# A change to a kernel

A Trainium2 kernel in Tile. Each change is traced through the code before it is run; then its result is given, and at the end why.

## The inputs

From the reference program:

~~~python
D_MODEL = 1024
BATCH = 1
SEQ = 256
DEPTH = 1
M_HEADS = 4
M_HEAD_DIM = 128
M_WIDTH = M_HEADS * M_HEAD_DIM
M_CONV = 4
M_CHUNK = 64
A_HEADS = 8
A_HEAD_DIM = 64
A_WIDTH = A_HEADS * A_HEAD_DIM
MOBA_BLOCK = 256
MOBA_TOPK = 3
Q_BLOCK = 64
ROPE_THETA = 10000.0
D_FF = ((8 * D_MODEL + 3 * 256 - 1) // (3 * 256)) * 256
N_MOD = 6
IN_SPLITS = (M_WIDTH, M_WIDTH, M_WIDTH, M_WIDTH, M_HEADS, M_HEADS, A_WIDTH, A_WIDTH, A_WIDTH, D_MODEL, D_MODEL)
D_IN = 4 * M_WIDTH + 2 * M_HEADS + 3 * A_WIDTH + 2 * D_MODEL
F_GATE_OFFSET = 4 * M_WIDTH + M_HEADS
RMS_EPS = 1e-6
POOL_WINDOWS = (2, 4, 8, 16)
N_POOL_GROUPS = len(POOL_WINDOWS)
POOL_GROUP_DIM = D_MODEL // 8
POOL_WIDTH = N_POOL_GROUPS * POOL_GROUP_DIM
SSD_WIDTH = D_MODEL
SSD_HEAD_DIM = 64
SSD_HEADS = SSD_WIDTH // SSD_HEAD_DIM
SSD_GROUPS = 2
HEADS_PER_GROUP = SSD_HEADS // SSD_GROUPS
SSD_STATE = 128
SSD_CONV = 4
SSD_CHUNK = 128
CONV_DIM = SSD_WIDTH + 2 * SSD_GROUPS * SSD_STATE
PEER_HEADS = 8
D_KEY = 256
def setup_inputs(seed=0):
    out = dict(first_inputs(seed))
    for name, value in second_inputs(seed + 1).items():
        if name != "x":
            out[name + "_2"] = value
    return out
def setup_inputs(seed=0):
    import zlib
    import numpy as np
    out = dict(_drawn_inputs(seed))
    spreads = {}
    factors = {'ada_b': 2.704,
     'norm1_g': 8.0,
     'norm2_g': 7.099,
     'conv_b': 64.0,
     'm_norm_g': 8.0,
     'norm_mix_2': 6.003,
     'norm_ffn_2': 22.064,
     'pool_b_2': 8.0,
     'pool_scale_2': 3.61,
     'conv_b_2': 21.836,
     'd_skip_2': 200.0,
     'ssd_norm_2': 36.118,
     'norm_final_2': 25.711}
    for name, (base, spread) in spreads.items():
        noise = np.random.default_rng([zlib.crc32(name.encode()), seed]).standard_normal(out[name].shape)
        drawn = base * np.exp(spread * noise) if base else spread * noise
        out[name] = jnp.asarray(drawn.astype(out[name].dtype))
    for name, factor in factors.items():
        out[name] = (out[name] * factor).astype(out[name].dtype)
    return out
~~~

## The kernel

This version passes the check below. Parts that the changes do not touch are left out, as marked.

~~~python
from contextlib import ExitStack
import numpy as np
import concourse.bass as bass
import concourse.tile as tile
from concourse import mybir
from concourse._compat import with_exitstack
F32 = mybir.dt.float32
F32R = mybir.dt.float32r
BF = mybir.dt.bfloat16
F16 = mybir.dt.float16
I32 = mybir.dt.int32
U32 = mybir.dt.uint32
AF = mybir.ActivationFunctionType
OP = mybir.AluOpType
AX = mybir.AxisListType
P = 128
T = 256
TE = T + 2
D = 1024
KD = 8
# ... lines 21 to 26 left out
PRM = [
    ("ab1", 48), ("ab2", 48), ("n1", 8), ("n2", 8), ("nf", 8), ("nmix", 8), ("nffn", 8), ("nfin", 8),
    ("ssdn", 8), ("bmq", 4), ("bmk", 4), ("bmo", 4), ("baq", 4), ("bak", 4), ("bga", 8), ("bgb", 8),
    ("cw1", 32), ("cb1", 8), ("mng", 4), ("cw2", 48), ("cb2", 12), ("poolb", 4), ("pools", 4), ("dsk", 8),
    ("bif", 1), ("dtb", 1), ("alog", 1),
]
PO = {}
_o = 0
for _n, _w in PRM:
    PO[_n] = (_o, _w)
# ... lines 37 to 43 stand in the diff
for _t, _l in enumerate((CST, CS1, CS3)):
    _o = 0
    for _n, _w in _l:
        CO[_n] = (_t, _o, _w)
        _o += _w
    NCST.append(_o)
# ... lines 50 to 52 left out
def two_block_kernel(ctx, tc, I, out, dbg=None):
    nc = tc.nc
    V, S, G, PE = nc.vector, nc.scalar, nc.gpsimd, nc.tensor
    const = ctx.enter_context(tc.tile_pool(name="const", bufs=1))
    ppool = ctx.enter_context(tc.tile_pool(name="pp", bufs=3, space=bass.MemoryType.PSUM))
    spool = ctx.enter_context(tc.tile_pool(name="sp", bufs=5, space=bass.MemoryType.PSUM))
    rawp = ctx.enter_context(tc.tile_pool(name="raw", bufs=4))
    hip = ctx.enter_context(tc.tile_pool(name="hi", bufs=3))
    lop = ctx.enter_context(tc.tile_pool(name="lo", bufs=3))
    hpool = ctx.enter_context(tc.tile_pool(name="hp", bufs=1))
# ... lines 63 to 69 stand in the diff
    def after(ins, prev):
        tc.add_manual_dep(ins.ins, prev.ins.name, mybir.DependencyInfo(
            mybir.DependencyClass.NoSync, mybir.DependencyReason.DATA), reason="issue order")
    def table(name):
        p = S.preload_act_table_set(name)
        for o in tab["ops"] or [tab["pre"]]:
# ... lines 76 to 82 left out
    def act(*a, **k):
        i = S.activation(*a, **k)
        after(i, tab["pre"])
        tab["ops"].append(i)
        return i
    def pp():
        return ppool.tile([P, 512], F32, name="pp")
    def sp():
        return spool.tile([P, 512], F32, name="sp")
    prm = const.tile([P, NPRM], F32, name="prm")
    cst = [const.tile([P, NCST[0]], F32, name="cst"), None, None]
    xT = const.tile([P, KD, T], F32, name="xT")
    hH = hpool.tile([P, KD, TE], F32R, name="hH")
    hL = hpool.tile([P, KD, TE], F32R, name="hL")
    cur["crow"] = crow = smallp.tile([P, D], F32, name="crow", bufs=1)
    mod = const.tile([P, 96], F32, name="mod")
    gs = const.tile([P, 4, KD], F32, name="gs")
# ... lines 100 to 107 stand in the diff
    eps = const.tile([P, 1], F32, name="eps")
    V.memset(eps, 1e-6)
    eps2 = const.tile([P, 1], F32, name="eps2")
    V.memset(eps2, 1e-12)
    def pc(n, i=0, w=1):
        o, _ = PO[n]
        return prm[:, o + i:o + i + w]
    def cs_(n):
        t, o, w = CO[n]
        return cst[t][:, o:o + w]
    ident = cs_("ident")
    V.memset(ones, 1.0)
    items = []
    def ada_list(w, ms, kind="g"):
        return [(kind[(i * KD + k) % len(kind)], I["ada%d" % w][m, k], (w, m, k)) for i, m in enumerate(ms) for k in range(KD)]
    def w_items(name, n, mix=(), lo=0):
        at = {}
        for j, a in enumerate(mix):
            at.setdefault(lo + (j * (n - lo)) // len(mix), []).append(a)
        for i in range(n):
# ... lines 128 to 152 stand in the diff
        upto, nw = pos + 1, 0
        while upto < len(items) and nw < LA:
            nw += items[upto][0] == "w"
            upto += 1
        while st["prep"] < min(upto, len(items)):
            i = st["prep"]
            kind, ap, info = items[i]
            if kind == "c":
                late.pop(0)()
            elif kind == "w":
                raw = rawt()
                dma(raw, ap)
# ... lines 165 to 174 stand in the diff
    def do_ada(kind, raw, info):
        w, m, k = info
        o = (w - 1) * 48 + m * 8 + k
        if kind == "d":
            V.scalar_tensor_tensor(raw, raw, 1.0, cur["crow"], OP.mult, OP.mult, accum_out=mod[:, o:o + 1])
        else:
            G.tensor_tensor(raw, raw, cur["crow"], OP.mult)
        def rest():
            if kind == "g":
                S.activation(raw, raw, AF.Copy, accum_out=mod[:, o:o + 1])
            if k == KD - 1 and (w, m) not in ((1, 0), (1, 1)):
                V.tensor_tensor(mod[:, o - 7:o + 1], mod[:, o - 7:o + 1], pc("ab%d" % w, m * 8, 8), OP.add)
        if kind == "d" or (w, m) == (1, 0):
            flush()
            rest()
        else:
            pending.append(rest)
# ... lines 192 to 195 left out
    def ada_run():
        while st["pos"] < len(items) and items[st["pos"]][0] != "w":
# ... lines 198 to 200 left out
            if items[i][0] != "c":
                do_ada(items[i][0], held.pop(i), items[i][2])
            st["pos"] += 1
    def nxt():
        flush()
        ada_run()
        i = st["pos"]
        prep(i)
        st["pos"] += 1
        return held.pop(i)
# ... lines 211 to 213 left out
    def mm3(ps, lh, ll, rh, rl, start, stop):
        PE.matmul(ps, lh, rh, start=start, stop=False)
        PE.matmul(ps, lh, rl, start=False, stop=False)
        PE.matmul(ps, ll, rh, start=False, stop=stop)
    cur["h"] = (hH, hL, T)
    def proj(ps):
        hi, lo = nxt()
        mH, mL, n = cur["h"]
        for k in range(KD):
            b = slice(k * P, (k + 1) * P)
            mm3(ps[:, :n], hi[:, b], lo[:, b], mH[:, k, :n], mL[:, k, :n], k == 0, k == KD - 1)
    gens = []
    def tick():
        if gens:
            try:
                next(gens[0])
            except StopIteration:
                gens.pop(0)
# ... lines 232 to 234 left out
    def rstd_of(ps, n, name, bias=None, pool=None):
        pool = pool or smallp
        l = pool.tile([P, T], F32, name="lnt", bufs=1)
        act(l, ps, AF.Ln, bias=eps if bias is None else bias, scale=1.0 / n)
        r = pool.tile([P, T], F32, name=name, bufs=1)
        act(r, l, AF.Exp, scale=-0.5)
# ... lines 241 to 243 left out
        PE.matmul(ps, ones, sq, start=(k == 0), stop=(k == n - 1))
    def square(src, scale=None):
        sq = smallp.tile([P, T], F32, name="sq", bufs=3)
# ... lines 247 to 269 left out
    def residual(emit, w, m, gi, wsh, msh, dH, dL, scale=None, plain=False, post=None):
# ... lines 271 to 276 left out
        for e in range(8):
# ... lines 278 to 280 left out
            src = ps[:, :T]
            if post is not None:
                src = smallp.tile([P, T], F32, name="mt", bufs=3)
                V.tensor_tensor(src, ps[:, :T], post, OP.mult)
            V.scalar_tensor_tensor(xT[:, e], src, mcol(w, m, e), xT[:, e], OP.mult, OP.add)
            S.activation(dH[:, e, :T], xT[:, e], AF.Copy, scale=g)
            V.scalar_tensor_tensor(dL[:, e, :T], xT[:, e], g, dH[:, e, :T].bitcast(F32), OP.mult, OP.subtract)
            sq = square(xT[:, e], None if scale is None else scale[:, e:e + 1])
            if e == 0:
                V.tensor_copy(acc, sq)
            elif e < 7:
                V.tensor_tensor(acc, acc, sq, OP.add)
            else:
                PE.matmul(o_[:, :T], ones, acc, start=True, stop=False)
                PE.matmul(o_[:, :T], ones, sq, start=False, stop=True)
            if plain:
                sq = square(xT[:, e])
                if e == 0:
                    V.tensor_copy(accp, sq)
                else:
                    V.tensor_tensor(accp, accp, sq, OP.add)
        cur["h"] = (dH, dL, TE)
        return o_, accp
    silu_set()
    for j in range(2):
        cps = sp()
        PE.matmul(cps, ones[0:1], craw[0:1, j * 512:(j + 1) * 512], start=True, stop=True)
        act(crow[:, j * 512:(j + 1) * 512], cps, AF.Silu)
    def load_bias_row(dst, ap):
        dma(dst, bass.AP(tensor=ap.tensor, offset=ap.offset, ap=[[0, P], [1, D]]))
    def late2():
# ... lines 312 to 319 stand in the diff
        bv = q1.tile([P, D], F32, name="bv")
        wif = q1.tile([P, KD, 64], F32, name="wif")
        def late1():
            dma(cst[0], I["cst0"])
            pa = I["pos"]
# ... lines 325 to 331 stand in the diff
        sx = q1.tile([P, 512], F32, name="sx", tag="rt")
        for k in range(4):
            src = xT[:, 2 * k:2 * k + 2].rearrange("p a b -> p (a b)")
            if k == 0:
# ... lines 336 to 375 stand in the diff
        fp = q1.tile([4, T], F32, name="fp")
        S.activation(li, gp[0:4, :T], AF.Identity, bias=pc("bif")[0:4])
        S.activation(fp, gp[32:36, :T], AF.Identity, bias=pc("bif")[32:36])
        grow = q1.tile([4, T], F32, name="grow")
        Mrow = q1.tile([4, T], F32, name="Mrow")
        thr = q1.tile([4, T], F32, name="thr")
# ... lines 382 to 385 left out
        act(t4, t4, AF.Exp, scale=-1.0)
        act(l4, t4, AF.Ln, bias=1.0)
        V.scalar_tensor_tensor(l4, fp, 0.0, l4, OP.min, OP.subtract)
        o4 = q1.tile([4, T], F32, name="o4")
        V.memset(o4, 1.0)
        V.tensor_tensor_scan(Frow, o4, l4, 0.0, OP.mult, OP.add)
        V.tensor_tensor(grow, li, Frow, OP.subtract)
        V.tensor_tensor_scan(Mrow, grow, grow, 0.0, OP.max, OP.max)
        V.tensor_tensor(t4, Frow, Mrow, OP.add)
        silu_set()
        trig = q1.tile([P, 4, T], F32, name="trig", tag="ro")
        ang = trig[:, 0]
        V.tensor_copy(ang, posr)
        V.tensor_scalar(ang, ang, cs_("invf"), None, op0=OP.mult)
        kk = trig[:, 1]
        V.tensor_scalar(kk, ang, 1.0 / TWO_PI, MAGIC, op0=OP.mult, op1=OP.add)
        k2 = trig[:, 2]
        V.tensor_scalar(k2, kk, MAGIC, None, op0=OP.subtract)
# ... lines 404 to 416 left out
        act(cos_t, aab, AF.Sin, scale=-1.0, bias=cs_("half_pi"))
        zp = [q1.tile([P, 3 + T], F32, name="zp%d" % i) for i in range(4)]
        for z in zp:
            G.memset(z[:, 0:3], 0.0)
        qk = q1.tile([P, 8, T], F32, name="qk")
        def conv(z, wn, wi, acc, eng=V):
            eng.tensor_scalar(acc, z[:, 0:T], pc(wn, wi * 4), 0.0, op0=OP.mult, op1=OP.add)
            for j in range(1, 4):
                V.scalar_tensor_tensor(acc, z[:, j:j + T], pc(wn, wi * 4 + j), acc, OP.mult, OP.add)
        for i in range(8):
            z = zp[i % 4]
            S.activation(z[:, 3:], accs[i // 2][:, (i % 2) * T:(i % 2 + 1) * T], AF.Identity,
                         bias=pc("bmq" if i < 4 else "bmk", i % 4))
            acc = w1.tile([P, T], F32, name="acc")
            conv(z, "cw1", i, acc)
            act(qk[:, i], acc, AF.Silu, bias=pc("cb1", i))
        for i in range(4):
            S.activation(smo[:, i], accs[4 + i // 2][:, (i % 2) * T:(i % 2 + 1) * T], AF.Identity, bias=pc("bmo", i))
        def vproj(dst, bo):
            pss = [pp(), pp()]
            for s in range(4):
                hi, lo = nxt()
                for kq in range(2):
                    k = 2 * s + kq
                    b = slice(kq * 512, kq * 512 + 512)
                    for th in range(2):
                        tb = slice(th * P, th * P + P)
                        mm3(pss[th], hH[:, k, tb], hL[:, k, tb], hi[:, b], lo[:, b], k == 0, k == KD - 1)
# ... lines 445 to 452 stand in the diff
            gcp = sp()
            for sb in range(2):
                PE.matmul(gcp[:, sb * 4:sb * 4 + 4], grow[:, sb * P:(sb + 1) * P], ident[0:4, 0:4], start=True, stop=True)
            gcol = q1.tile([P, 2, 4], F32, name="gcol")
            V.tensor_copy(gcol, gcp[:, :8].rearrange("p (s h) -> p s h", s=2))
            E = q1.tile([P, 4, 384], F32, name="E")
            sel4 = cs_("sel4")
            for hp in range(2):
                mb = sp()
                for j in range(2):
                    h = 2 * hp + j
                    PE.matmul(mb[:, j * T:(j + 1) * T], sel4[0:4, h * P:(h + 1) * P], Mrow, start=True, stop=True)
                for j in range(2):
                    h = 2 * hp + j
                    V.scalar_tensor_tensor(E[:, h, 0:T], mb[:, j * T:(j + 1) * T], gcol[:, 0, h:h + 1], cs_("mA"),
                                           OP.subtract, OP.max)
                    V.scalar_tensor_tensor(E[:, h, T:384], mb[:, j * T + P:(j + 1) * T], gcol[:, 1, h:h + 1],
                                           cs_("mA")[:, :P], OP.subtract, OP.max)
                act(E[:, 2 * hp:2 * hp + 2], E[:, 2 * hp:2 * hp + 2], AF.Exp, scale=-1.0)
                yield
            for h in range(4):
                ss = sp()
# ... lines 475 to 480 left out
            act(thr, t4, AF.Exp, scale=-1.0)
# ... lines 482 to 492 left out
            for hp in range(2):
                nm = sp()
                for j in range(2):
                    h = 2 * hp + j
                    PE.matmul(nm[:, j * T:(j + 1) * T], vm[:, 0, h * P:(h + 1) * P], E[:, h, 0:T], start=True, stop=False)
                    PE.matmul(nm[:, j * T + P:(j + 1) * T], vm[:, 1, h * P:(h + 1) * P], E[:, h, T:], start=False, stop=True)
                nps.append(nm)
            yield
            yield
            selr = cs_("selr")
            for hp in range(2):
                rb = sp()
                for j in range(2):
                    h = 2 * hp + j
                    PE.matmul(rb[:, j * T:(j + 1) * T], selr[:, h * P:(h + 1) * P], rd, start=True, stop=True)
                rs = w1.tile([P, 512], F32, name="rs", bufs=3)
                S.activation(rs, rb, AF.Copy)
                V.tensor_tensor(hm[:, 2 * hp:2 * hp + 2].rearrange("p a b -> p (a b)"), nps[hp], rs, OP.mult)
                yield
            for hp in range(2):
                hv = hm[:, 2 * hp:2 * hp + 2].rearrange("p a b -> p (a b)")
                sq = w1.tile([P, 512], F32, name="sq5", tag="rs", bufs=3)
                S.activation(sq, hv, AF.Square)
                ms = sp()
                PE.matmul(ms, ones, sq, start=True, stop=True)
                ln = w1.tile([P, 512], F32, name="ln5", tag="rs", bufs=3)
                act(ln, ms, AF.Ln, scale=1.0 / P, bias=eps)
                act(ln, ln, AF.Exp, scale=-0.5)
                V.tensor_tensor(hv, hv, ln, OP.mult)
# ... lines 522 to 545 stand in the diff
        ya = q1.tile([P, 2, 4, T], F32R, name="ya", tag="qk")
        yaH, yaL = ya[:, 0], ya[:, 1]
        identb = q1.tile([P, P], BF, name="identb")
        V.tensor_copy(identb, ident)
        trib = q1.tile([P, P], BF, name="trib")
        V.tensor_copy(trib, cs_("tri"))
        def moba():
            P1 = q1.tile([P, 8, T], F32, name="P1", tag="rin")
            P0 = q1.tile([P, 8, P], F32, name="P0", tag="rt")
            nm = q1.tile([P, 16], F32, name="nm")
            sm = q1.tile([P, 16], F32, name="sm")
            for tt in (1, 0):
                ns = (tt + 1) * P
# ... lines 559 to 575 stand in the diff
                    if r % 2:
                        yield
            rc = q1.tile([P, 16], F32, name="rc")
            V.reciprocal(rc, sm)
# ... lines 580 to 593 stand in the diff
                for j in range(2):
                    h = 2 * hp + j
                    tp = sp()
                    PE.transpose(tp[:, 0:P], P0[:, h], ident)
                    PE.transpose(tp[:, P:T], P1[:, h, 0:P], ident)
                    PE.transpose(tp[:, T:384], P1[:, h, P:T], ident)
                    S.activation(ptile[:, j], tp[:, :384], AF.Copy)
                yield
                yp = sp()
                for j in range(2):
                    h = 2 * hp + j
                    PE.matmul(yp[64 * j:64 * j + 64, 0:T], va[:, 0, h * 64:h * 64 + 64], ptile[:, j, 0:T], start=True, stop=False)
                    PE.matmul(yp[64 * j:64 * j + 64, P:T], va[:, 1, h * 64:h * 64 + 64], ptile[:, j, T:], start=False, stop=True)
                S.activation(yaH[:, hp], yp[:, :T], AF.Copy)
                V.tensor_tensor(yaL[:, hp], yp[:, :T], yaH[:, hp].bitcast(F32), OP.subtract)
        gens.append(moba())
        sg = q1.tile([P, 8, 2, T], F32, name="sg")
        for ab in range(2):
            for i in range(8):
                ps = pp()
                proj(ps)
                S.activation(sg[:, i, ab], ps[:, :T], AF.Identity, bias=pc("bga" if ab == 0 else "bgb", i))
                tick()
        drain_gens()
        table("sigmoid_and_others")
        act(smo, smo, AF.Sigmoid)
        ada_run()
        act(crow, cur["c"], AF.Sigmoid)
        G.tensor_tensor(crow, crow, cur["c"], OP.mult)
        ymH = q1.tile([P, 4, T], F32R, name="ymH", tag="vm")
        ymL = q1.tile([P, 4, T], F32R, name="ymL", tag="E")
        for h in range(4):
            V.scalar_tensor_tensor(hm[:, h], hm[:, h], pc("mng", h), smo[:, h], OP.mult, OP.mult)
            S.activation(ymH[:, h], hm[:, h], AF.Copy)
            V.tensor_tensor(ymL[:, h], hm[:, h], ymH[:, h].bitcast(F32), OP.subtract)
        act(sg, sg, AF.Sigmoid)
        mgH = q1.tile([P, 8, T], F32R, name="mgH", tag="rin")
        mgL = q1.tile([P, 8, T], F32R, name="mgL", tag="ro")
# ... lines 632 to 634 left out
        for e in range(8):
            ps = pp()
            hi, lo = nxt()
# ... lines 638 to 648 left out
        act(nfe, nfe, AF.Exp, scale=0.5)
# ... lines 650 to 653 left out
        o2, _ = residual(lambda ps, e: proj(ps), 1, 2, 1, 1, 3, hH, hL)
        r2 = rstd_of(o2[:, :T], D, "rstd")
    silu_set()
    with ExitStack() as p2:
# ... lines 658 to 689 left out
        def down(ps, e):
            for f in range(NF):
# ... lines 692 to 694 left out
                hi, lo = cur["s"]
# ... lines 696 to 708 left out
    with ExitStack() as p3:
        q3 = p3.enter_context(tc.tile_pool(name="q3", bufs=1))
# ... lines 711 to 740 left out
        S.activation(dt, dt, AF.Identity, bias=dc)
        S.activation(ea, dt, AF.Abs)
        act(ea, ea, AF.Exp, scale=-1.0)
        act(ea, ea, AF.Ln, bias=1.0)
# ... lines 745 to 750 left out
        cols = q3.tile([P, 2, 2, 16], F32, name="cols")
# ... lines 752 to 757 left out
        identb = q3.tile([P, P], BF, name="identb")
        V.tensor_copy(identb, ident)
        trib = q3.tile([P, P], BF, name="trib")
        V.tensor_copy(trib, cs_("mB"))
        yv = q3.tile([P, 8, T], F32, name="yv")
        M = q3.tile([P, 16, 384], F32, name="M")
# ... lines 764 to 780 left out
        for a, src in enumerate((dt, Arow)):
            for sb in range(2):
                c0 = (a * 2 + sb) * 16
# ... lines 784 to 790 left out
        for i in (8, 9, 10, 11):
# ... lines 792 to 794 left out
            for h in range(4 * i - 32, 4 * i - 28):
                ab = sp()
# ... lines 797 to 836 left out
        def poolg(i):
# ... lines 838 to 840 left out
            for lv in range(i + 1):
                s_ = w3.tile([P, 16 + T], F32, name="win%d" % lv)
                lo_ = (2 << lv) - 1
# ... lines 844 to 869 left out
        for i in range(8):
# ... lines 871 to 875 left out
            sq = square(yv[:, i])
# ... lines 877 to 887 left out
        srt = w3.tile([P, T], F32, name="srt", bufs=1)
        act(srt, cur["lnt"], AF.Exp, scale=0.5)
        for i in range(4):
            G.tensor_tensor(pv[:, i], pv[:, i], srt, OP.mult)
            S.activation(mixP[:, i, 0], pv[:, i], AF.Copy)
            V.tensor_tensor(mixP[:, i, 1], pv[:, i], mixP[:, i, 0].bitcast(F32), OP.subtract)
        ob = {}
        def out2(ps, e):
            if e == 0:
                ob["ps"] = [ps, pp(), pp()]
                cur["ob"] = {1: ob["ps"][1], 2: ob["ps"][2]}
# ... lines 899 to 904 left out
            for a, f in run:
                b = WO2.index((a, f))
                if b % 8 == 0:
                    cur["s"] = nxt()
                hi, lo = cur["s"]
                c = slice((b % 8) * P, (b % 8 + 1) * P)
                m_ = mixS[:, f] if f < 8 else mixP[:, f - 8]
                mm3(ob["ps"][a][:, :T], hi[:, c], lo[:, c], m_[:, 0], m_[:, 1], f == 0, f == 11)
        for k in range(KD):
            V.scalar_tensor_tensor(xT[:, k], xT[:, k], pc("nf", k), rstdf, OP.mult, OP.mult)
        ada_run()
        flush()
# ... lines 917 to 922 stand in the diff
    i2d = wp.tile([P, T, 2], F16, name="i2d")
    gd = [wp.tile([P, T, 2], F16, name="gd%d" % j) for j in range(2)]
    iob = wp.tile([P, P], F16, name="iob")
    V.tensor_copy(iob, cs_("iota"))
    def dblock(n2):
        ps = pp()
        proj(ps)
        act(W[n2 // 64][:, n2 % 64], ps[:, :T], AF.Gelu)
    with ExitStack() as p4:
        q4 = p4.enter_context(tc.tile_pool(name="q4", bufs=1))
        w4 = p4.enter_context(tc.tile_pool(name="w4", bufs=1))
        keys = q4.tile([P, 2, 8, P], F32, name="keys")
        G.dma_start(keys, I["keys"])
        qT = q4.tile([P, 16, T], F32, name="qT")
        se = [[q4.tile([P, P], F32, name="se%d%d" % (tt, hf)) for hf in range(2)] for tt in range(2)]
        gat = [q4.tile([P, 8, 16], F32, name="gat%d" % tt) for tt in range(2)]
        def topk(hq, tt):
            tb = slice(tt * P, (tt + 1) * P)
            hs = slice(4 * hq, 4 * hq + 4)
            vv, xx = [], []
            for hf in range(2):
                s_ = w4.tile([P, 4, P], F32, name="s%d" % hf)
                ps = sp()
                for j in range(4):
                    h = hq * 4 + j
                    PE.matmul(ps[:, j * P:(j + 1) * P], qT[:, 2 * h + hf, tb], keys[:, hf, h], start=True, stop=True)
                S.activation(s_, ps.rearrange("p (a b) -> p a b", a=4), AF.Copy)
# ... lines 950 to 996 left out
            V.tensor_reduce(su, ga_, AX.X, OP.add)
            V.reciprocal(su, su)
            V.tensor_tensor(ga_, ga_, su.unsqueeze(2).to_broadcast([P, 4, 16]), OP.mult)
            yield
            if hq == 1:
                tp = sp()
                for j, a in enumerate((se[tt][0], se[tt][1], gat[tt].rearrange("p a b -> p (a b)"))):
                    PE.transpose(tp[:, j * P:(j + 1) * P], a, ident)
                V.tensor_copy(i1d[:, tb], tp[:, 0:P].unsqueeze(2).to_broadcast([P, P, 2]))
                V.tensor_copy(i2d[:, tb], tp[:, P:T].unsqueeze(2).to_broadcast([P, P, 2]))
                gr = w4.tile([P, P], F32, name="gr")
                S.activation(gr, tp[:, T:384], AF.Copy, scale=GSC)
                V.tensor_copy(gd[0][:, tb], gr.unsqueeze(2).to_broadcast([P, P, 2]))
                V.tensor_tensor(gr, gr, gd[0][:, tb, 0], OP.subtract)
                V.tensor_copy(gd[1][:, tb], gr.unsqueeze(2).to_broadcast([P, P, 2]))
# ... lines 1012 to 1015 left out
        for i in range(16):
            ps = pp()
            proj(ps)
            if i < 4:
                c = w4.tile([P, 1], F32, name="qc", bufs=2)
                V.tensor_copy(c, ps[:, T:T + 1])
                V.tensor_tensor(qT[:, i], ps[:, :T], r4, OP.mult)
                S.activation(qT[:, i], qT[:, i], AF.Identity, bias=c)
            else:
                S.activation(qT[:, i], ps[:, :T], AF.Copy)
# ... lines 1026 to 1040 stand in the diff
    W[1] = wp1.tile([P, 64, T], F32, name="W1")
    q5 = ctx.enter_context(tc.tile_pool(name="q5", bufs=2))
    GT = 8
    def gstage(hf):
        for g0 in range(0, T, GT):
            tsl = slice(g0, g0 + GT)
            A = q5.tile([P, GT, 64, 2], F16, name="A")
            V.tensor_tensor(A, iob.rearrange("p (n d) -> p n d", d=2)[:, None].to_broadcast([P, GT, 64, 2]),
                            i1d[:, tsl, None, :].to_broadcast([P, GT, 64, 2]), OP.is_equal)
            yield
            B = q5.tile([P, 2, GT, 32, 2], F16, name="B")
            V.tensor_tensor(B[:, 0], iob[:, hf * 64:hf * 64 + 64].rearrange("p (n d) -> p n d", d=2)[:, None]
                            .to_broadcast([P, GT, 32, 2]), i2d[:, tsl, None, :].to_broadcast([P, GT, 32, 2]), OP.is_equal)
            for j in (1, 0):
                V.tensor_tensor(B[:, j], B[:, 0], gd[j][:, tsl, None, :].to_broadcast([P, GT, 32, 2]), OP.mult)
            yield
            ps = pp()
# ... lines 1058 to 1065 left out
    def wsplit(n2):
        src = W[n2 // 64][:, n2 % 64:n2 % 64 + 4]
# ... lines 1068 to 1084 left out
    for n2 in range(64, 128):
# ... lines 1086 to 1088 left out
        for _ in range(3 if n2 % 4 == 0 else 2):
# ... lines 1090 to 1095 left out
        act(e, c, AF.Exp, scale=-1.0)
        V.tensor_scalar(e, e, 1.0, None, op0=OP.add)
# ... lines 1098 to 1106 left out
    def umm(j, hl, w, n2, prev=None):
        (hi, lo), (wH, wL) = hl, w[n2 % 4]
# ... lines 1109 to 1118 left out
    for n2 in range(128 - NLAST):
# ... lines 1120 to 1128 left out
        for _ in range(3 - n2 % 2):
# ... lines 1130 to 1139 left out
    for e in range(8):
# ... lines 1141 to 1146 left out
        sq = W[0][:, 8 + e - 1:8 + e + 1]
# ... lines 1148 to 1152 left out
        if e >= 3:
            for j in range(2):
                PE.matmul(fs[:, :T], ones, sq[:, j], start=e == 3 and j == 0, stop=e == 7 and j == 1)
        for j in (e - 1, e):
            G.tensor_scalar(xT[:, j], xT[:, j], pc("nfin", j), 0.0, op0=OP.mult, op1=OP.add)
    lf = q5.tile([P, T], F32, name="lf", tag="B")
    act(lf, fs[:, :T], AF.Ln, bias=eps, scale=1.0 / D)
    rf = q5.tile([P, T], F32, name="rf", tag="B")
    act(rf, lf, AF.Exp, scale=-0.5)
    for eng, a, n in ((V, 0, 2), (G, 2, 2), (V, 4, 2), (V, 6, 2)):
        eng.tensor_tensor(xT[:, a:a + n], xT[:, a:a + n], rf[:, None].to_broadcast([P, n, T]), OP.mult)
        dma(out[:, a:a + n], xT[:, a:a + n])
def _layout(inputs):
    f = np.float32
    a = {k: np.asarray(v) for k, v in inputs.items()}
    def cols(v):
        return np.asarray(v).reshape(-1, P).T
    def slabs(w):
        k, n = w.shape
        return np.ascontiguousarray(w.reshape(k // P, P, n // P, P).transpose(2, 1, 0, 3))
    prm = np.zeros((P, NPRM), f)
    def put(n, v):
        o, w = PO[n]
        prm[:v.shape[0], o:o + w] = v
    win = a["w_in"][0]
    b_in = a["b_in"][0]
    M = 512
    o_mq, o_mk, o_mv, o_mo, o_mi, o_mf = 0, M, 2 * M, 3 * M, 4 * M, 4 * M + 4
# ... lines 1181 to 1188 stand in the diff
                 ("nffn", "norm_ffn_2"), ("nfin", "norm_final_2"), ("ssdn", "ssd_norm_2"), ("mng", "m_norm_g"),
                 ("cb1", "conv_b"), ("cb2", "conv_b_2"), ("poolb", "pool_b_2"), ("pools", "pool_scale_2")):
        put(n, cols(a[k].reshape(-1)))
# ... lines 1192 to 1199 stand in the diff
    put("cw2", a["conv_w_2"][0].reshape(4, 12, P).transpose(2, 1, 0).reshape(P, 48))
    put("dsk", cols(np.repeat(a["d_skip_2"][0], 64)))
    bif = np.zeros((36, 1), f)
    bif[0:4, 0] = b_in[o_mi:o_mi + 4]
    bif[32:36, 0] = b_in[o_mf:o_mf + 4]
    put("bif", bif)
    put("dtb", a["dt_bias_2"][0][:, None])
    put("alog", a["a_log_2"][0][:, None])
    cst = [np.zeros((P, n), f) for n in NCST]
    def cput(n, v):
        t, o, w = CO[n]
        cst[t][:v.shape[0], o:o + w] = v
    i = np.arange(P)
    cput("ident", np.eye(P, dtype=f))
    low = np.where(i[:, None] > i[None, :], f(BIG), f(0))
    cput("mA", np.concatenate([low, np.zeros((P, P), f)], 1))
    cput("mB", -low)
    cput("tri", -low.T)
    cput("iota", np.broadcast_to(i.astype(f), (P, P)))
    half = np.arange(32, dtype=f) / f(32)
    cput("invf", np.tile(f(10000.0) ** (-half), 4)[:, None].astype(f))
    cput("half_pi", np.full((P, 1), np.pi / 2, f))
    cput("invc", np.broadcast_to(np.concatenate([1.0 / np.minimum(np.arange(16) + 1, w) for w in (2, 4, 8, 16)]).astype(f), (P, 64)))
    selr = np.zeros((P, 4, P), f)
    sel4 = np.zeros((4, 4, P), f)
    selt = np.zeros((4, P), f)
    for h in range(4):
        selr[32 * h, h] = 1
        sel4[h, h] = 1
        selt[h, 32 * h:32 * h + 32] = 1
# ... lines 1230 to 1235 stand in the diff
        return w.reshape(4, 2, P, 512).transpose(0, 2, 1, 3)
    def full(w):
        return slabs(w).reshape(-1, P, 1024)
    def flat(w, order=None):
        b = slabs(w).transpose(0, 2, 1, 3)
# ... lines 1241 to 1252 stand in the diff
    pm = np.concatenate([slabs(a["p_mlstm"][0]), slabs(a["p_moba"][0])], axis=2).reshape(8, P, 1024)
    wg, wu = full(a["w_gate"][0]), full(a["w_up"][0])
    wgu = np.stack([wg, wu], 1).reshape(44, P, 1024)
    w2 = a["w_in_2"][0]
    win2 = np.concatenate([full(w2[:, 2560:3072]), full(w2[:, 1536:2560]), full(w2[:, 0:512]), full(w2[:, 512:1536])])
    keys = np.stack([a["sub_keys1_2"][0].transpose(2, 0, 1), a["sub_keys2_2"][0].transpose(2, 0, 1)], 1)
    edn = a["expert_down_2"][0].reshape(P, P, KD, P).transpose(1, 3, 2, 0)
    eup = a["expert_up_2"][0].reshape(P, P, D).transpose(1, 0, 2)
    C = np.ascontiguousarray
    return {
        "xT": C(a["x"][0].reshape(T, KD, P).transpose(2, 1, 0)),
        "prm": prm, "cst0": cst[0], "cst1": cst[1], "cst2": cst[2], "pos": C(a["positions"]),
        "bv": C(np.concatenate([b_in[o_mv:o_mv + M], b_in[o_av:o_av + M]])[None]),
        "wif": C(wif.reshape(KD, P, 64).transpose(1, 0, 2)),
        "wdt": C(w2[:, 3072:3088].reshape(KD, P, 16).transpose(1, 0, 2)),
        "plw": C(a["pool_w_2"][0].transpose(1, 0, 2)),
        "keys": C(keys),
        "ada1": ada(a["ada_w"][0]), "ada2": ada(a["w_ada_2"][0]), "wst": C(w_st),
        "cr": C(np.concatenate([a["c"], a["c_2"]])),
        "win": C(w_i), "pmo": C(pm), "wout": C(full(a["w_out"][0])), "wgu": C(wgu), "wdn": flat(a["w_down"][0]),
        "win2": C(win2), "wout2": flat(np.concatenate([a["w_out_2"][0][512:], a["w_out_2"][0][:512]]), WO2), "wq": C(full(a["w_query_2"][0])),
        "edn": C(edn).reshape(P, P, 1024), "eup": C(eup),
    }
def _trace(nc, arrays, debug=False):
    I = {}
    for name, v in arrays.items():
        I[name] = nc.dram_tensor("in_" + name, v.shape, mybir.dt.from_np(v.dtype), kind="ExternalInput").ap()
    out = nc.dram_tensor("out_0", (P, KD, T), F32, kind="ExternalOutput").ap()
# ... lines 1281 to 1292 left out
~~~

## The check

Each version is built for the chip and then run in the instruction-level simulator with its race detector on. The run must end, and the outputs must be finite and agree with the reference within bounds. A version can fail by a data race, a semaphore race, a deadlock, NaN or inf, wrong values, a read of memory that it has not written, or a refusal by the build. The simulator fills memory that was never written with NaN and refuses most reads of bytes that still belong to an earlier tile. Tile gives a tile its slot at its first write; tiles of one tag take their slots in the order in which the code first writes them, while other ready work may be reordered; a deadlock over slots is found when the kernel is built.

## Change 1, to the kernel above

~~~diff
--- before.py
+++ after.py
@@ -37,7 +37,7 @@
     _o += _w
 NPRM = _o
 CST = [("ident", 128), ("iota", 128), ("invf", 1), ("half_pi", 1)]
-CS1 = [("mA", 256), ("tri", 128), ("selr", 512), ("sel4", 512), ("selt", 128)]
+CS1 = [("mA", 256), ("tri", 128), ("selr", 512), ("sel4", 512), ("selt", 128), ("rotT", 128)]
 CS3 = [("mB", 128), ("invc", 64)]
 CO = {}
 NCST = []
@@ -63,7 +63,11 @@
     front = ctx.enter_context(ExitStack())
     smallp = front.enter_context(tc.tile_pool(name="small", bufs=2))
     adap = front.enter_context(tc.tile_pool(name="ada", bufs=2))
+    ring = [0]
     def rawt():
+        ring[0] += 1
+        if ring[0] % 3 == 0 and "back" not in cur:
+            return adap.tile([P, 1024], F32, name="ada")
         return rawp.tile([P, 1024], F32, name="raw")
     cur = {}
     tab = {"pre": None, "ops": []}
@@ -100,8 +104,14 @@
     ones = const.tile([P, P], F32, name="ones")
     def dma(dst, src):
         tc.keep_in_program_order(nc.sync.dma_start(dst, src))
-    craw = rawt()
+    p1 = ExitStack()
+    q1 = p1.enter_context(tc.tile_pool(name="q1", bufs=1))
+    smo = q1.tile([P, 4, T], F32, name="smo")
+    vm = q1.tile([P, 2, 512], F32, name="vm")
+    craw = smo.rearrange("p a b -> p (a b)")
     dma(craw[0:1], I["cr"][0:1])
+    brow = vm.rearrange("p a b -> p (a b)")
+    dma(brow[0:1], I["bv"])
     for i in range(4):
         dma(xT[:, 2 * i:2 * i + 2], I["xT"][:, 2 * i:2 * i + 2])
     dma(prm, I["prm"])
@@ -128,25 +138,27 @@
             items.append(("w", I[name][i], None))
             items.extend(at.get(i, []))
     late = []
+    def front_ada(k):
+        if k < KD:
+            items.append(("d", I["ada1"][1, k], (1, 1, k)))
+            items.append(("g" if k else "d", I["ada1"][0, k], (1, 0, k)))
     for k in range(KD):
-        items.append(("d", I["ada1"][1, k], (1, 1, k)))
-        items.append(("g" if k else "d", I["ada1"][0, k], (1, 0, k)))
+        front_ada(k)
         items.append(("w", I["wst"][k], None))
-        if k % 2 == 0:
-            items.append(("w", I["wst"][8 + k // 2], None))
+        items.append(("w", I["wst"][8 + k], None))
     items.append(("c", None, None))
-    w_items("win", 32, ada_list(1, [2, 3, 4, 5], "g"))
+    w_items("win", 28, ada_list(1, [2, 3, 4, 5], "g"), 2)
     items.append(("c", None, None))
     w_items("pmo", 8)
     w_items("wout", 8)
-    w_items("wgu", 44, ada_list(2, [0, 1, 2], "g"), 8)
-    w_items("wdn", 22, ada_list(2, [3, 4], "g"))
+    w_items("wgu", 44, ada_list(2, [0, 1, 2], "d"), 10)
+    w_items("wdn", 22, ada_list(2, [3, 4], "d"))
     w_items("win2", 24)
     w_items("wout2", 12)
     w_items("wq", 16)
     w_items("edn", 128)
     w_items("eup", 128, [("c", None, None)] + ada_list(2, [5], "d"), 68)
-    LA = 2
+    LA = 2 if 1 else 3
     st = {"pos": 0, "prep": 0}
     held = {}
     def prep(pos):
@@ -165,10 +177,14 @@
                 hi = hip.tile([P, 1024], F32R, name="hi")
                 lo = lop.tile([P, 1024], F32R, name="lo")
                 S.activation(hi, raw, AF.Copy)
-                cur["lo"] = V.tensor_tensor(lo, raw, hi.bitcast(F32), OP.subtract)
+                cur["n"] = cur.get("n", 0) + 1
+                if cur.get("gp") and cur["n"] % cur["gp"] == 0:
+                    G.tensor_tensor(lo, raw, hi.bitcast(F32), OP.subtract)
+                else:
+                    cur["lo"] = V.tensor_tensor(lo, raw, hi.bitcast(F32), OP.subtract)
                 held[i] = (hi, lo)
             else:
-                raw = rawt() if kind == "d" else adap.tile([P, 1024], F32, name="ada")
+                raw = rawt()
                 dma(raw, ap)
                 held[i] = raw
             st["prep"] += 1
@@ -312,8 +328,7 @@
         cur["c"] = adap.tile([P, D], F32, name="ada")
         load_bias_row(cur["c"], I["cr"][1:2])
     late.append(late2)
-    with ExitStack() as p1:
-        q1 = p1.enter_context(tc.tile_pool(name="q1", bufs=1))
+    with p1:
         w1 = p1.enter_context(tc.tile_pool(name="w1", bufs=2))
         cst[1] = q1.tile([P, NCST[1]], F32, name="cst1")
         posr = q1.tile([P, T], I32, name="posr")
@@ -325,7 +340,6 @@
             dma(posr, bass.AP(tensor=pa.tensor, offset=pa.offset, ap=[[0, P], [1, T]]))
             dma(wif, I["wif"])
             dma(cst[1], I["cst1"])
-            load_bias_row(bv, I["bv"])
         late.insert(0, late1)
         sin_t = q1.tile([P, T], F32, name="sin_t")
         cos_t = q1.tile([P, T], F32, name="cos_t")
@@ -336,40 +350,55 @@
                 S.activation(sx, src, AF.Square)
             else:
                 sq = q1.tile([P, 512], F32, name="sx%d" % k, tag=("ro", "rin", "E")[k - 1])
-                S.activation(sq, src, AF.Square)
+                if k % 2:
+                    G.tensor_tensor(sq, src, src, OP.mult)
+                else:
+                    S.activation(sq, src, AF.Square)
                 V.tensor_tensor(sx, sx, sq, OP.add)
         nps = sp()
         for k in range(2):
             sumsq_mm(nps[:, :T], sx[:, k * T:(k + 1) * T], k, 2)
         lnexp()
         r1 = rstd_of(nps[:, :T], D, "rstd")
+        for j in range(2):
+            bps = sp()
+            PE.matmul(bps, ones[0:1], brow[0:1, j * 512:(j + 1) * 512], start=True, stop=True)
+            S.activation(bv[:, j * 512:(j + 1) * 512], bps, AF.Copy)
         nA = const.tile([16, 1], F32, name="nA")
         act(nA, pc("alog")[0:16], AF.Exp)
-        accs = [sp() for _ in range(4)] + [pp(), pp()]
-        smo = q1.tile([P, 4, T], F32, name="smo")
+        accs = [sp() for _ in range(5)] + [pp()]
+        mvs = [pp(), pp()]
         for k in range(KD):
             ada_run()
             mk = mod[:, :16].rearrange("p (m k) -> p m k", k=8)[:, :, k]
             V.tensor_tensor(mk, mk, prm[:, PO["ab1"][0]:][:, :16].rearrange("p (m k) -> p m k", k=8)[:, :, k], OP.add)
             V.scalar_tensor_tensor(gs[:, 0, k:k + 1], mod[:, 8 + k:9 + k], 1.0, pc("n1", k), OP.add, OP.mult)
             mod_tile(hH, hL, r1, 0, 1, 0, k)
-            slabs = [(nxt(), 0)]
-            if k % 2 == 0:
-                mo = nxt()
-            slabs.append((mo, 512 * (k % 2)))
+            qh, ql = nxt()
+            oh, ol = nxt()
+            def mv():
+                for th in range(2):
+                    tb = slice(th * P, th * P + P)
+                    mm3(mvs[th], hH[:, k, tb], hL[:, k, tb], oh[:, 512:], ol[:, 512:], k == 0, k == KD - 1)
+            if k == KD - 1:
+                mv()
+                for th in range(2):
+                    V.tensor_tensor(vm[:, th], mvs[th], bv[:, 0:512], OP.add)
             for e in range(12):
-                (hi, lo), c0 = slabs[e // 8]
-                b = slice(c0 + (e % 8) * P, c0 + (e % 8 + 1) * P)
+                hi, lo = (qh, ql) if e < 8 else (oh, ol)
+                b = slice((e % 8) * P, (e % 8 + 1) * P)
                 o = accs[e // 2][:, (e % 2) * T:(e % 2 + 1) * T]
                 PE.matmul(o, hi[:, b], hH[:, k, :T], start=(k == 0 and e % 2 == 0), stop=False, skip_group_check=True)
                 PE.matmul(o, hi[:, b], hL[:, k, :T], start=False, stop=False, skip_group_check=True)
                 PE.matmul(o, lo[:, b], hH[:, k, :T], start=False, stop=(k == KD - 1 and e % 2 == 1), skip_group_check=True)
+            if k < KD - 1:
+                mv()
         ada_run()
         wifH = q1.tile([P, KD, 64], F32R, name="wifH")
         wifL = q1.tile([P, KD, 64], F32R, name="wifL")
         S.activation(wifH, wif, AF.Copy)
         V.tensor_tensor(wifL, wif, wifH.bitcast(F32), OP.subtract)
-        gp = sp()
+        gp = pp()
         for k in range(KD):
             mm3(gp[0:64, :T], wifH[:, k], wifL[:, k], hH[:, k, :T], hL[:, k, :T], k == 0, k == KD - 1)
         li = q1.tile([4, T], F32, name="li")
@@ -445,8 +474,6 @@
                 tick()
             for th in range(2):
                 V.tensor_tensor(dst[:, th], pss[th], bv[:, bo:bo + 512], OP.add)
-        vm = q1.tile([P, 2, 512], F32, name="vm")
-        vproj(vm, 0)
         hm = q1.tile([P, 4, T], F32, name="hm")
         lnexp()
         def mlstm():
@@ -522,24 +549,24 @@
                 yield
         gens.append(mlstm())
         rin = q1.tile([P, 8, T], F32, name="rin")
-        for qki in range(2):
-            for g in range(2):
-                for ab in range(2):
-                    ps = pp()
-                    proj(ps)
-                    S.activation(rin[:, ab * 4 + qki * 2 + g], ps[:, :T], AF.Identity,
-                                 bias=pc("baq" if qki == 0 else "bak", g * 2 + ab))
-                    tick()
         ro = q1.tile([P, 8, T], F32, name="ro")
-        rt = q1.tile([P, 4, T], F32, name="rt")
-        cb = cos_t[:, None, :].to_broadcast([P, 4, T])
-        sb_ = sin_t[:, None, :].to_broadcast([P, 4, T])
-        V.tensor_tensor(ro[:, 0:4], rin[:, 0:4], cb, OP.mult)
-        V.tensor_tensor(rt, rin[:, 4:8], sb_, OP.mult)
-        V.tensor_tensor(ro[:, 0:4], ro[:, 0:4], rt, OP.subtract)
-        V.tensor_tensor(ro[:, 4:8], rin[:, 4:8], cb, OP.mult)
-        V.tensor_tensor(rt, rin[:, 0:4], sb_, OP.mult)
-        V.tensor_tensor(ro[:, 4:8], ro[:, 4:8], rt, OP.add)
+        cb = cos_t[:, None, :].to_broadcast([P, 2, T])
+        sb_ = sin_t[:, None, :].to_broadcast([P, 2, T])
+        def rope(i):
+            ps = sp()
+            PE.matmul(ps, cs_("rotT"), rin[:, i:i + 2].rearrange("p a t -> p (a t)"), start=True, stop=True)
+            rt = w1.tile([P, 2, T], F32, name="rot", tag="rs", bufs=3)
+            V.tensor_tensor(ro[:, i:i + 2], rin[:, i:i + 2], cb, OP.mult)
+            V.tensor_tensor(rt, ps.rearrange("p (a t) -> p a t", a=2), sb_, OP.mult)
+            V.tensor_tensor(ro[:, i:i + 2], ro[:, i:i + 2], rt, OP.add)
+        for i in range(8):
+            ps = pp()
+            proj(ps)
+            S.activation(rin[:, i], ps[:, :T], AF.Identity, bias=pc("baq" if i < 4 else "bak", i % 4))
+            tick()
+            if i % 2 == 0 and i:
+                rope(i - 2)
+        rope(6)
         va = q1.tile([P, 2, 512], F32, name="va")
         vproj(va, 512)
         drain_gens()
@@ -559,17 +586,14 @@
                 for r in range(4):
                     ps = sp()
                     for g in range(2):
-                        rows = slice(32 * r, 32 * r + 32)
-                        o = ps[:, g * T:g * T + ns]
-                        for half in range(2):
-                            PE.matmul(o, ro[rows, half * 4 + g, tt * P:(tt + 1) * P], ro[rows, half * 4 + 2 + g, :ns],
-                                      start=(half == 0), stop=False)
+                        rows = slice(64 * g, 64 * g + 64)
+                        PE.matmul(ps[:, g * T:g * T + ns], ro[rows, r, tt * P:(tt + 1) * P], ro[rows, 4 + r, :ns], start=True, stop=False)
                         PE.matmul(ps[:, g * T + tt * P:g * T + ns], identb, trib, start=False, stop=True)
                     c0 = tt * 8 + r * 2
                     V.tensor_reduce(nm[:, c0:c0 + 2], ps.rearrange("p (g s) -> p g s", g=2)[:, :, :ns], AX.X, OP.max)
                     V.tensor_scalar(nm[:, c0:c0 + 2], nm[:, c0:c0 + 2], -0.125, None, op0=OP.mult)
                     for g in range(2):
-                        h = g * 4 + r
+                        h = 2 * r + g
                         dst = P1[:, h] if tt else P0[:, h]
                         act(dst, ps[:, g * T:g * T + ns], AF.Exp, scale=0.125, bias=nm[:, c0 + g:c0 + g + 1],
                                      accum_out=sm[:, c0 + g:c0 + g + 1])
@@ -580,14 +604,9 @@
             for tt in (1, 0):
                 Pt = P1 if tt else P0
                 ns = (tt + 1) * P
-                V.tensor_tensor(Pt.rearrange("p (g r) s -> p r g s", g=2), Pt.rearrange("p (g r) s -> p r g s", g=2),
-                                rc[:, tt * 8:tt * 8 + 8].rearrange("p (r g) -> p r g", g=2).unsqueeze(3)
-                                .to_broadcast([P, 4, 2, ns]), OP.mult) if False else None
-                for r in range(4):
-                    for g in range(2):
-                        h = g * 4 + r
-                        c = tt * 8 + r * 2 + g
-                        V.tensor_scalar(Pt[:, h], Pt[:, h], rc[:, c:c + 1], None, op0=OP.mult)
+                for h in range(8):
+                    c = tt * 8 + h
+                    V.tensor_scalar(Pt[:, h], Pt[:, h], rc[:, c:c + 1], None, op0=OP.mult)
             yield
             for hp in range(4):
                 ptile = w1.tile([P, 2, 384], F32, name="PT")
@@ -917,6 +936,7 @@
         make_gs(3, 2, 4, "nffn")
         o2, _ = residual(out2, 2, 2, 3, 2, 3, hH, hL, post=rs3)
     front.close()
+    cur["back"] = True
     wp = ctx.enter_context(tc.tile_pool(name="wp", bufs=1))
     W = [wp.tile([P, 64, T], F32, name="W0"), None]
     i1d = wp.tile([P, T, 2], F16, name="i1d")
@@ -1026,15 +1046,18 @@
             if i == 3:
                 modulate(nH, nL, r4, 3, 2, 3, w4)
             if i == 7:
+                cur["gp"] = 2
                 gens += [topk(0, 0), topk(0, 1)]
             elif i > 7:
                 tick()
         gens += [topk(1, 0), topk(1, 1)]
         for n2 in range(64):
+            cur["gp"] = 2 if n2 < 28 else 0
             dblock(n2)
             tick()
         after(G.tensor_copy(hH[:, :, :T], nH), cur["g"])
         G.tensor_copy(hL[:, :, :T], nL)
+        cur["gp"] = 0
         cur["h"] = (hH, hL, T)
         drain_gens()
     wp1 = ctx.enter_context(tc.tile_pool(name="wp1", bufs=1))
@@ -1181,8 +1204,6 @@
     o_aq = 4 * M + 8
     o_ak, o_av, o_ga = o_aq + M, o_aq + 2 * M, o_aq + 3 * M
     o_gb = o_ga + D
-    perm = np.concatenate([np.concatenate([np.arange(32) + (4 * g + r) * 64 + 32 * h for r in range(4)])
-                           for g in range(2) for h in range(2)])
     put("ab1", cols(a["ada_b"][0]))
     put("ab2", cols(a["b_ada_2"][0]))
     for n, k in (("n1", "norm1_g"), ("n2", "norm2_g"), ("nf", "normf_g"), ("nmix", "norm_mix_2"),
@@ -1192,8 +1213,8 @@
     put("bmq", cols(b_in[o_mq:o_mq + M]))
     put("bmk", cols(b_in[o_mk:o_mk + M]))
     put("bmo", cols(b_in[o_mo:o_mo + M]))
-    put("baq", cols(b_in[o_aq + perm]))
-    put("bak", cols(b_in[o_ak + perm]))
+    put("baq", cols(b_in[o_aq:o_aq + M]))
+    put("bak", cols(b_in[o_ak:o_ak + M]))
     put("bga", cols(b_in[o_ga:o_ga + D]))
     put("bgb", cols(b_in[o_gb:o_gb + D]))
     put("cw1", a["conv_w"][0].reshape(4, 8, P).transpose(2, 1, 0).reshape(P, 32))
@@ -1230,6 +1251,11 @@
     cput("selr", selr.reshape(P, 512))
     cput("sel4", sel4.reshape(4, 512))
     cput("selt", selt)
+    rot = np.zeros((P, P), f)
+    lo_ = i[i % 64 < 32]
+    rot[lo_ + 32, lo_] = -1.0
+    rot[lo_, lo_ + 32] = 1.0
+    cput("rotT", rot)
     def ada(w):
         return np.ascontiguousarray(w.reshape(D, 6, KD, P).transpose(1, 2, 3, 0))
     def vslab(w):
@@ -1241,12 +1267,11 @@
         b = b.reshape(-1, P, P) if order is None else np.stack([b[e, f] for e, f in order])
         return np.ascontiguousarray(b.reshape(-1, 8, P, P).transpose(0, 2, 1, 3)).reshape(-1, P, 1024)
     w_i = np.concatenate([
-        vslab(win[:, o_mv:o_mv + M]).reshape(4, P, 1024),
-        full(win[:, o_aq + perm]), full(win[:, o_ak + perm]),
+        full(win[:, o_aq:o_aq + 2 * M]),
         vslab(win[:, o_av:o_av + M]).reshape(4, P, 1024),
         full(win[:, o_ga:o_ga + D]), full(win[:, o_gb:o_gb + D])])
     w_st = np.concatenate([win[:, o_mq:o_mq + 2 * M].reshape(KD, P, 1024),
-                           vslab(win[:, o_mo:o_mo + M]).reshape(4, P, 1024)])
+                           np.concatenate([win[:, o_mo:o_mo + M], win[:, o_mv:o_mv + M]], 1).reshape(KD, P, 1024)])
     wif = np.zeros((D, 64), f)
     wif[:, 0:4] = win[:, o_mi:o_mi + 4]
     wif[:, 32:36] = win[:, o_mf:o_mf + 4]
~~~

### Trace

1. The diff, hunk by hunk.
- `CS1` gains `rotT` (128 columns, 512 B per partition in `cst1`).
- `rawt()` counts in `ring`; each third tile comes from `adap` (2 slots), the others from `rawp` (4), until `"back"` is in `cur`.
- `p1`/`q1` open early; `smo` and `vm` come first and lend partition 0 to `craw` and `brow`.
- Item list: `wst` becomes 16 slabs alternating, `win` 28, ada2 items become kind "d", and ada tiles use `rawt()`.
- `prep` may place the `lo` subtraction on `G`.
- `bv` is built by a ones-matmul; two squares move to `G`.
- `accs` = 5 sp + 1 pp, `mvs` = 2 pp, `gp` moves from sp to pp, and the V projection moves into the front loop.
- RoPE uses a rotation matmul; moba uses 64-row heads; the host layout changes to match.
- `cur["back"]` and `cur["gp"]` are set.

2. `craw` and `brow`. `smo` [P,4,256] flattens to 1024 columns and `vm` [P,2,512] to 1024. `dma(craw[0:1], I["cr"][0:1])` and `dma(brow[0:1], I["bv"])` each write partition 0. The readers are `PE.matmul(cps, ones[0:1], craw[0:1, ...])` and `PE.matmul(bps, ones[0:1], brow[0:1, ...])`, partition 0 only, so no unwritten byte is read. `smo` is rewritten by the four `S.activation(smo[:, i], ...)` and `vm` by `V.tensor_tensor(vm[:, th], ...)` for th 0 and 1, both whole. They are the same tile objects, so these overwrites are tracked against the earlier matmul reads. `bv` gets columns 0..511 and 512..1023 from `bps`, before both uses. Closed.

3. Pools. The opening order stays const … small, ada, q1, w1; `with p1:` closes q1 and w1 at the old place. Growth is 512 B for `rotT`; `smo` and `vm` already existed. The old `rt` tile shared its tag with `sx` and `P0` (4096 B), so removing it saves nothing. Growth is small.

4. PSUM banks in the front loop. Are eight enough? `cps`, `nps` and the two `bps` are sp tiles, each read by ScalarE before `accs` in code. At k=0, e=0,2,4,6,8 take the five sp banks, e=10 takes one pp bank, and `mv()` takes the other two. All eight are in use through k=7. At k=7 `mv()` goes first, then `V.tensor_tensor(vm[:, th], mvs[th], bv[:, 0:512])` frees two pp banks. `gp = pp()` is first written afterwards and finds a free one. Could `gp` instead wait for `accs[5]`, whose reader `S.activation(smo...)` comes later? Slots are drawn from a free pool, and the `mvs` banks are free with no dependence on `gp`. The printed lines up to `smo` write no other PSUM tile; lines 382-385 and 404-416 are left out. Closed on the printed lines.

5. Accumulation flags. For e even at k=0, `start=True` clears the bank's bits; e odd writes the other 256 columns with start False and overwrites, as the Trainium skill's PSUM page describes for disjoint columns where only the first group issued sets first_mm. For `accs[5]`, e=10 starts and e=11 follows, the same. Each `mvs` bank has a single group over k=0..7, 512 columns, exactly one bank.

6. Data of `wst`. The host concatenates `o_mo` and `o_mv` on axis 1 and reshapes to (8,P,1024). Item 8+k holds row block k: mo in columns 0..511, mv in 512..1023. e=8..11 gives `b` = 0..511 of `oh`; `mv()` uses `oh[:, 512:]`. Both match. `win` now has 8 (q,k) + 4 (va) + 8 + 8 = 28 items; the consumers are 8 `proj`, 4 in `vproj(va, 512)`, and 16 gates. The removed `vproj(vm, 0)` took the four removed slabs. Closed.

7. Weight slots. At `nxt()` for `oh` of trip k, two more w are prepared: `qh` and `oh` of k+1. That makes four `hi` with `bufs=3`. The fourth waits for `qh` of k. Its release needs only the e<8 matmuls, which need `mod_tile` k, written earlier, and `accs` banks; neither depends on the fourth `hi`. At k=7, win1's `hi` waits for q_7, whose matmuls follow `mv()`, and that reads only `oh`, `ol`, hH and hL. The older stream also reached four at even k (q_k, mo, q_k+1, q_k+2). No cycle.

8. Raw slots. In front, d, g, q, o of the next trip are live: 4 tiles over 6 slots. With counts 1..4 one lands in `adap`; with 3..6 two do. Does `cur["c"]`, holding an `ada` slot from `late2` until the `G` multiply after the sigmoid, starve the ring? One `ada` slot remains. Its users are w raws, freed by the hi and lo ops; those wait only on earlier matmuls. A "g" tile is freed by its `G` multiply and `rest()`, which need the old `crow` and nothing later. The ada1 items all precede `late2`'s item, and `ada_run()` stands before `act(crow, cur["c"], ...)`. The ada2 items start after wgu slab 10, past the new `crow`. No circular wait.

9. `front.close()` with held tiles. At that point the items ahead are wq weights, whose raws are consumed within `prep`. No unread ada item is in `adap`. `cur["back"] = True` sends later tiles to `rawp`, including the last "d" items in `eup`. `cur` is defined after `rawt` but before any call. Closed.

10. Kind "d" for ada2: `V.scalar_tensor_tensor(..., accum_out=mod[:, o:o + 1])`, then `flush(); rest()`. At k=7 columns o-7..o have all been written in order before the bias add. Correct.

11. `G.tensor_tensor(lo, raw, hi.bitcast(F32), OP.subtract)` has all operands in SBUF; GpSimd is barred from PSUM. `G.tensor_tensor(sq, src, src, OP.mult)` is also SBUF only. `cur["lo"]` may be an older V op; its readers are not printed, and an ordering edge to an older instruction cannot point forward.

12. RoPE. `PE.matmul(ps, cs_("rotT"), rin[...])` gives out[m] = Σ rot[k,m] x[k]. With `rot[lo_+32, lo_] = -1`, out[lo] = -x[lo+32]; with `rot[lo_, lo_+32] = 1`, out[lo+32] = x[lo]. Then x·cos + out·sin gives lo·cos − hi·sin and hi·cos + lo·sin. `invf` is tiled 4 times over 32, so partition p has frequency p%32. Correct. At i=2, `rope(0)` reads rin 0,1; i=4 reads 2,3; i=6 reads 4,5; `rope(6)` comes last. `rotT` arrives by `dma(cst[1], I["cst1"])` in `late1`, pulled at k=7 of the front. `ps` fills one bank. Tag "rs" has 3 slots of 2048 B; `rot` is 2048 B and dies within the call. The printed generator holds two `nm` banks across yields, leaving three for `rb` and `ps`; lines 475-492 are left out.

13. Moba. Head h = 2r+g sits in tile r, partitions 64g..64g+63; k is in tile 4+r. For r=0, g=1: rows 64..127, `P1[:, 1]`. `c0+g` = tt*8+2r+g = tt*8+h, and the normalisation uses `c = tt*8 + h`. `va` uses `h*64`. All agree, and the biases `baq`/`bak` use the unpermuted columns. Could g=0 (rows 0-63) and g=1 (rows 64-127) collide in one bank as different row tiles? The PSUM page names row tiles of one tiling mode. Between the two stands `PE.matmul(..., identb, trib, ...)` over all 128 rows into the same bank, and queue order holds within the tile. g=1's start clears bits after g=0's group has ended. Closed.

14. Weighing. No fault was found. The riskiest new access is `gp` in pp with all eight banks taken, closed by the two `V.tensor_tensor(vm[:, th], mvs[th], ...)` reads that free pp banks before it. Slot starvation in `adap` and the 64-row moba matmuls come next. The forecast is that the version passes, with the remaining doubt in the unprinted lines of the generator and of the front.

Verdict before the run: it passes the check (chance of passing: 86 in 100).

### Result

The version failed with a data race.

~~~text
PsumBankConflict: PSUM bank conflict (core 0): PE WRITE(sp_1395) and the earlier PE WRITE(sp_1395) both use PSUM bank 6, partitions 0-31, and nothing orders them: the earlier instruction is PE instruction #672 and engine PE is only synchronized with PE instructions through #622. PSUM collision: two Tensor Engine matmuls from different row tiles (stationary operands at SBUF partitions 0 and 64, tiling mode 64x128) write the same PSUM bank quadrant (partitions 0-127 and 0-127) without ordering. The PE array runs different row tiles of one tiling mode concurrently; on trn2 this is NRT error 1004 (PSUM_COLLISION) at 4 or more fp32 columns per matmul and silently wrong sums at 1-2 columns.
Prior Instruction I-1396 :  PE Matmult out=[dt.float32@sp_1395_set:[[512, 128], [1, 256]]] in=[dt.float32@ro_847_set+1024:[[2048, 64], [1, 256]], dt.float32@ro_847_set+128:[[2048, 64], [1, 128]]] start_tensor_calc=True stop_tensor_calc=False tile_size=(64, 128) tile_position=(0, 0) 
Current Instruction I-1398 :  PE Matmult out=[dt.float32@sp_1395_set+256:[[512, 128], [1, 256]]] in=[dt.float32@ro_847_set+132096:[[2048, 64], [1, 256]], dt.float32@ro_847_set+131200:[[2048, 64], [1, 128]]] start_tensor_calc=True stop_tensor_calc=False tile_size=(64, 128) tile_position=(64, 0) 
~~~

## Trying a fix

The message names two PE writes to one tile, `sp_1395` in bank 6: I-1396 (PE instruction #672) from SBUF partition 0, columns 0 to 255, and I-1398 from partition 64, columns 256 to 511, both in mode 64x128. These are the `g` = 0 and `g` = 1 score matmuls. The change's `rows = slice(64 * g, 64 * g + 64)` varies inside one `ps`; the old `32 * r` did not. Step 13 raised this and closed it wrongly: the 128-row `identb` matmul between them does not satisfy the checker, and PE is synchronised only through #622. A repair can give each `ps` one row tile. Pairing equal halves of neighbouring `ro` tiles does so with the same number of `sp()` tiles. The `yp` matmuls keep full 128-row operands and need no mending.

~~~diff
--- before.py
+++ after.py
@@ -587,6 +587,7 @@
                     ps = sp()
                     for g in range(2):
-                        rows = slice(64 * g, 64 * g + 64)
-                        PE.matmul(ps[:, g * T:g * T + ns], ro[rows, r, tt * P:(tt + 1) * P], ro[rows, 4 + r, :ns], start=True, stop=False)
+                        rows = slice(64 * (r % 2), 64 * (r % 2) + 64)
+                        a = r - r % 2 + g
+                        PE.matmul(ps[:, g * T:g * T + ns], ro[rows, a, tt * P:(tt + 1) * P], ro[rows, 4 + a, :ns], start=True, stop=False)
                         PE.matmul(ps[:, g * T + tt * P:g * T + ns], identb, trib, start=False, stop=True)
                     c0 = tt * 8 + r * 2
@@ -594,5 +595,5 @@
                     V.tensor_scalar(nm[:, c0:c0 + 2], nm[:, c0:c0 + 2], -0.125, None, op0=OP.mult)
                     for g in range(2):
-                        h = 2 * r + g
+                        h = 2 * (r - r % 2 + g) + r % 2
                         dst = P1[:, h] if tt else P0[:, h]
                         act(dst, ps[:, g * T:g * T + ns], AF.Exp, scale=0.125, bias=nm[:, c0 + g:c0 + g + 1],
@@ -606,5 +607,5 @@
                 ns = (tt + 1) * P
                 for h in range(8):
-                    c = tt * 8 + h
+                    c = tt * 8 + h // 4 * 4 + h % 2 * 2 + h // 2 % 2
                     V.tensor_scalar(Pt[:, h], Pt[:, h], rc[:, c:c + 1], None, op0=OP.mult)
             yield
~~~

Each `ps` now holds heads 0 and 2, 1 and 3, 4 and 6, or 5 and 7, all from one row tile, and another tile reusing a bank waits for its readers. Sums land in columns in the order 0, 2, 1, 3 within each four heads, and the new `c` inverts that order. Slot counts and space stay as they were. The remaining risk is a second fault in the change that this stop hid, in the later ring, GpSimd or left-out lines. Chance of passing: 86 in 100.

The patched version passed the check.

The pass confirms that one row tile per `ps` satisfies the check; the patched version was not run on a chip. The patch cures the fault: `rows` is now fixed within each bank, and `h` and `c` follow the regrouping, as the passing values bear out. It adds no wait and keeps the 64-row heads and the rotation matmul. It gives up only that heads 2r and 2r+1 share a bank. No other printed place needs mending.

## Why change 1 failed

The Trainium skill's PSUM page decides the case: different row tiles of one tiling mode may not write one bank and quadrant at the same time, and software must order them. Before the change, `rows = slice(32 * r, 32 * r + 32)` served both `g` of a bank.

The skill reports real harm for such pairs. Whether the full-array matmul between these two separates them on a chip is not shown by any run.

The trace in hindsight. Step 13 went wrong. It asked the right question and closed it with "Between the two stands `PE.matmul(..., identb, trib, ...)` over all 128 rows into the same bank, and queue order holds within the tile." That a matmul of another tiling mode separates two row tiles was assumed; no rule the trace cited supports it. The TensorE page has matmuls of distinct row groups starting about 4 ns apart, so queue order alone is no separation.

The removed lines of the diff already showed what to compare: which rows change inside one `ps`, before and after.

Step 14 ranked `gp` in pp as the riskiest access and put "the 64-row moba matmuls" last, though they held the fault. The head mapping in step 13 was correct. The patched version changes that mapping only to follow its new pairs.

To carry over. When a change regroups matmuls with fewer than 128 contraction rows, list for each PSUM tile the start partitions of every stationary operand writing it. Two different row tiles of one mode in one bank quadrant need real ordering, and an intervening full-array matmul does not satisfy this checker.
